# A change to a kernel

A Trainium2 kernel in raw Bass. Each change is traced through the code before it is run; then its result is given, and at the end why.

## The inputs

From the reference program:

~~~python
D_MODEL = 1024
BATCH = 1
SEQ = 256
DEPTH = 2
PLE_DIM = 256
EPS = 1e-6
CHUNK = 64
ROPE_THETA = 10000.0
RET_HEADS = 4
RET_DK = 128
RET_DV = 256
RET_QK = RET_HEADS * RET_DK
RET_V = RET_HEADS * RET_DV
GDN_HEADS = 8
GDN_DK = 128
GDN_DV = 128
GDN_QK = GDN_HEADS * GDN_DK
GDN_V = GDN_HEADS * GDN_DV
GDN_CONV_DIM = 2 * GDN_QK + GDN_V
CONV_WIDTH = 4
D_FF = 2816
N_EXPERTS = 8
TOP_K = 2
D_FF_EXPERT = 1408
N_DENSE = (DEPTH + 1) // 2
N_MOE = DEPTH // 2
OFF_RQ = RET_QK
OFF_RK = OFF_RQ + RET_QK
OFF_RV = OFF_RK + RET_V
OFF_RG = OFF_RV + RET_V
OFF_GQKV = OFF_RG + GDN_CONV_DIM
OFF_GZ = OFF_GQKV + GDN_V
OFF_GA = OFF_GZ + GDN_HEADS
OFF_GB = OFF_GA + GDN_HEADS
OFF_MG_RET = OFF_GB + D_MODEL
D_IN = OFF_MG_RET + D_MODEL
SPLIT_IDX = (OFF_RQ, OFF_RK, OFF_RV, OFF_RG, OFF_GQKV, OFF_GZ, OFF_GA, OFF_GB, OFF_MG_RET)
N_MIXERS = 2
N_A_LAYERS = (DEPTH + 1) // 2
N_B_LAYERS = DEPTH // 2
HG_EXPAND = 128
HG_HEADS = D_MODEL // HG_EXPAND
HG_KDIM = HG_EXPAND
HG_CHUNK = 32
def setup_inputs(seed=0):
    out = dict(first_inputs(seed))
    for name, value in second_inputs(seed + 1).items():
        if name != "x":
            out[name + "_2"] = value
    return out
def setup_inputs(seed=0):
    import zlib
    import numpy as np
    out = dict(_drawn_inputs(seed))
    spreads = {}
    factors = {'norm_ple': 8.0}
    for name, (base, spread) in spreads.items():
        noise = np.random.default_rng([zlib.crc32(name.encode()), seed]).standard_normal(out[name].shape)
        drawn = base * np.exp(spread * noise) if base else spread * noise
        out[name] = jnp.asarray(drawn.astype(out[name].dtype))
    for name, factor in factors.items():
        out[name] = (out[name] * factor).astype(out[name].dtype)
    return out
~~~

## The kernel

This version passes the check below. Parts that the changes do not touch are left out, as marked.

~~~python
from contextlib import ExitStack
import numpy as np
import concourse.bass as bass
from concourse import mybir
F32 = mybir.dt.float32
U32 = mybir.dt.uint32
I32 = mybir.dt.int32
ALU = mybir.AluOpType
ACT = mybir.ActivationFunctionType
AX = mybir.AxisListType.X
P = 128
T = 256
# ... lines 13 to 18 left out
GH = 8
# ... lines 20 to 26 left out
HG_C = 32
# ... lines 28 to 31 left out
def shape_constants():
# ... lines 33 to 49 left out
    for n, d in enumerate(DIL):
# ... lines 51 to 53 left out
        c[f"at{n}"] = np.where(np.concatenate([dg, off, dg], 1), 0.0, NEG).astype(f)
    c["hg"] = ((i[:, None] <= i[None, :]) & (i[:, None] // HG_C == i[None, :] // HG_C)).astype(f)
    c["reset"] = np.tile((np.arange(T) % HG_C != 0).astype(f), (P, 1))
    half = 64
# ... lines 58 to 75 left out
def host_layout(x):
# ... lines 77 to 82 left out
    for l in range(DEPTH):
# ... lines 84 to 89 left out
        b[f"alog{l}"] = np.broadcast_to(x["a_log"][l][None, :], (P, GH))
        b[f"dtb{l}"] = np.broadcast_to(x["dt_bias"][l][None, :], (P, GH))
# ... lines 92 to 99 left out
def build(nc, columns, ins, out, unit_freed):
    ctx = ExitStack()
    with ctx:
# ... lines 103 to 114 left out
        work = sb("work", [P, 26 * 1024])
# ... lines 116 to 149 left out
        act_step, dve_step, pool_step = sem("act_step"), sem("dve_step"), sem("pool_step")
# ... lines 151 to 172 left out
        hg_q, hg_f, hg_lb, hg_ff, hg_ln, hg_b, hg_exp, hg_mul, hg_nat, hg_a, hg_s = (
            sem(n) for n in ("hg_q", "hg_f", "hg_lb", "hg_ff", "hg_ln", "hg_b", "hg_exp", "hg_mul", "hg_nat", "hg_a", "hg_s"))
# ... lines 175 to 199 left out
        def slab_list():
            def wide(name, w, k0, n, c0, c):
                slabs.append((name, w[k0:k0 + n * P, c0:c0 + c].rearrange("(k p) c -> p k c", p=P), n, c))
            def linear(name, w, c0, width, kt=KT):
                for j in range(width // 512):
                    for half in range(kt // 4):
                        wide(name, w, half * 512, 4, c0 + j * 512, 512)
            def quad(name, w, c0):
                for j, half in ((1, 1), (0, 0), (1, 0), (0, 1)):
                    wide(name, w, half * 512, 4, c0 + j * 512, 512)
# ... lines 210 to 237 left out
            for l in range(DEPTH):
                if l % 2 == 0:
                    w = ins["hgrn_w_in_2"][0]
                    linear("hq", w, 0, D)
                    linear("hf", w, D, D)
                    quad("hv", w, 2 * D)
                    quad("hgt", w, 3 * D)
                    linear("ho", ins["hgrn_w_out_2"][0], 0, D)
                else:
                    w = ins["attn_w_in_2"][0]
                    for g in range(3):
                        for j in range(3):
                            linear(f"at{g}{j}", w, (3 * g + j) * D, D)
# ... lines 251 to 277 left out
        PER_E = len(ffn_slabs())
# ... lines 279 to 291 left out
        def tick(s_, by=1):
            ticks[id(s_)] = ticks.get(id(s_), 0) + by
            last[0] = (s_, ticks[id(s_)])
            if s_ is psum_full:
                full_at[current[0]] = last[0]
            return s_
        def take_unit(pe, name, slot=None, held=True):
            if slot is None:
                slot = next_slot[0] % ring_pairs[0]
                next_slot[0] = slot + 1
            slot_of[name], pair_before[name] = slot, holds.get(slot)
            holds[slot] = current[0] = name
            if held and pair_before[name] in freed:
                k_, v_ = freed[pair_before[name]]
                pe.wait_ge(by_name[k_], v_)
            return ps[slot]
        def filled(name):
            full_at[name] = last[0]
        def full(eng, name):
            eng.wait_ge(*full_at[name])
            return ps[slot_of[name]]
        def free(name):
            freed_now[name] = (name_of[id(last[0][0])], last[0][1])
# ... lines 315 to 318 left out
        def dstep(dve, i_):
            steps["dve"] += 1
            i_.then_inc(tick(dve_step), 1)
            dve.wait_ge(dve_step, steps["dve"])
# ... lines 323 to 336 left out
        def linear_t(pe, slab, unit, src=uT, first=None, early=False, between=None, ready=None):
# ... lines 338 to 350 left out
            filled(unit)
        def linear_t_tile(pe, acc, w, half, m, src, first=None):
            for k in range(4):
                if first is not None:
                    u_wait(pe, first, half * 4 + k)
                mm = pe.matmul(acc[:, m * T:(m + 1) * T], w[:, k, m * P:(m + 1) * P],
                               src[:, half * 4 + k, :], start=(half == 0 and k == 0 and m % 2 == 0),
                               stop=(half == 1 and k == 3), skip_group_check=True)
            return mm
        def linear_n(pe, slab, unit, src=uT, halves=2):
# ... lines 361 to 368 left out
            filled(unit)
# ... lines 370 to 376 left out
        def quad_pe(pe, slab, natural, src=uT, sums=tq, sums_ready=None, first=None, s1=None, before_last=None):
# ... lines 378 to 381 left out
            at = {q: n + extra[0] + i for i, q in enumerate(("A22", "A11", "A21", "A12"))}
            u1 = take_unit(pe, f"{slab}1")
            u0 = take_unit(pe, f"{slab}0")
            quad_at[slab] = (at, u0, u1, s1, first is not None)
# ... lines 386 to 389 left out
            def weights(q):
                return ring[:, at[q] % R, :].rearrange("p (k c) -> p k c", c=512)
            def product(what, acc, w, x, start, u0_=None, free_slab=False):
                if natural:
                    for k in range(4):
                        if u0_ is not None:
                            u_wait(pe, first, u0_ + k)
                        mm = pe.matmul(acc, x[:, k, :], w[:, k, :], start=(start and k == 0), stop=True, skip_group_check=True)
                        if free_slab and k == 0:
                            mm.then_inc(tick(slab_used), 1)
                else:
                    for m in range(4):
                        for k in range(4):
                            if u0_ is not None and m == 0:
                                u_wait(pe, first, u0_ + k)
                            mm = pe.matmul(acc[:, m * P:(m + 1) * P], w[:, k, m * P:(m + 1) * P], x[:, k, :],
                                           start=(start and m == 0 and k == 0), stop=True, skip_group_check=True)
# ... lines 407 to 412 left out
            for what in order:
                if what == "P4":
                    if sums_ready is not None:
                        pe.wait_ge(tq_ready, sums_ready)
                    slab_wait(pe, at["A22"])
                    product(what, d, weights("A22"), T4, True)
                elif what == "P1":
                    slab_wait(pe, at["A11"])
                    product(what, a, weights("A11"), B11, True, None if first is None else 0)
                elif what == "P2":
                    slab_wait(pe, at["A12"])
# ... lines 424 to 449 left out
        def quad_snaps(act, slab, snaps, which=("P4", "P1", "P5", "P6")):
# ... lines 451 to 460 left out
        def quad_sums_dve(dve, slab, part):
            Q = quad_no[slab]
            at, _, _, s1, _ = quad_at[slab]
            A22, A11, A21, A12 = (ring[:, at[q] % R, :] for q in ("A22", "A11", "A21", "A12"))
            if part == 0:
                if s1 is None:
                    phase_wait(dve, slab, "P4")
                slab_wait(dve, at["A22"])
                slab_wait(dve, at["A21"])
                dve.tensor_tensor(A22 if s1 is None else s1, A21, A22, ALU.add).then_inc(tick(q_sum), 1)
            elif part == 1:
                slab_wait(dve, at["A11"])
# ... lines 473 to 478 left out
            else:
                phase_wait(dve, slab, "P2")
                slab_wait(dve, at["A12"])
# ... lines 482 to 556 left out
        def sum_pe(pe, name):
# ... lines 558 to 560 left out
            for t in range(TT):
                pe.matmul(acc[:, t:t + 1], sq_acc[:, t * P:(t + 1) * P], ones[:, 0:1], start=(t == 0), stop=False,
                          skip_group_check=True)
            pe.wait_ge(sq_done, 4 * n + 4)
            for t in range(TT):
                mm = pe.matmul(acc[:, t:t + 1], sqb[:, 7, t * P:(t + 1) * P], ones[:, 0:1], start=False, stop=True,
                               skip_group_check=True)
# ... lines 568 to 604 left out
        def halves_pe(pe, name, src, lo_ready, lo_n, slab, unit, dst, early=False):
# ... lines 606 to 608 left out
            def part(j, half):
# ... lines 610 to 616 left out
                if half:
                    filled(f"{unit}{j}")
# ... lines 619 to 711 left out
        def rope_pool(pool, n, dst, cos):
            pool.wait_ge(rope_in, n + 1)
            pool.tensor_tensor(dst.rearrange("p (a t) -> p a t", a=4), rope_x[n % 2].rearrange("p (a t) -> p a t", a=4),
                               cos.unsqueeze(1).broadcast_to([P, 4, T]), ALU.mult).then_inc(tick(rope_cos), 1)
        def rope_dve(dve, n, dst, sin, half, scale=None):
# ... lines 717 to 719 left out
            for a in (0, half):
                b = half - a
                i_ = dve.tensor_tensor(rope_tmp[a:a + half].rearrange("p (a t) -> p a t", a=4),
                                       rope_x[n % 2][b:b + half].rearrange("p (a t) -> p a t", a=4),
                                       sin[b:b + half].unsqueeze(1).broadcast_to([half, 4, T]), ALU.mult)
# ... lines 725 to 727 left out
            if scale is not None:
                dstep(dve, i_)
                d4 = dst.rearrange("p (a t) -> p a t", a=4)
                i_ = dve.tensor_tensor(d4, d4, scale.unsqueeze(1).broadcast_to([P, 4, T]), ALU.mult)
# ... lines 732 to 796 left out
        def mixer_tail_pe(pe, l):
# ... lines 798 to 817 left out
            for t in range(TT):
                acc = take_unit(pe, f"v{l}{t}")
                for n in range(GH):
# ... lines 821 to 825 left out
            pe.matmul(acc[:, 0:GH], triu, g0, start=True, stop=True)
            pe.matmul(acc[:, GH:2 * GH], ones, g0, start=True, stop=False)
            mm = pe.matmul(acc[:, GH:2 * GH], triu, g1, start=False, stop=True)
# ... lines 829 to 840 left out
        def beside_pe(pe, l, i):
# ... lines 842 to 853 left out
            if m == 3:
                mm.then_inc(tick(slab_used), 1)
                filled(unit)
        def solve_pe(pe, l, half):
            def spread(n):
                i = l * GH + n
# ... lines 860 to 866 left out
            def gram(n):
                i = l * GH + n
# ... lines 869 to 931 left out
            for i in range(HALF):
                c = slice(i * P, (i + 1) * P)
                c2 = slice(512 + i * P, 512 + (i + 1) * P)
# ... lines 935 to 938 left out
        def mixer_act(act, l):
# ... lines 940 to 983 left out
            for half in range(2):
                s = 2 * l + half
                for n in range(half * HALF, half * HALF + HALF):
                    i = l * GH + n
# ... lines 988 to 1005 left out
            turn_lo_act(act, f"ogdn{l}", oT, col(f"gdn_gn{l}").broadcast_to([P, KT]))
# ... lines 1007 to 1030 left out
        def mixer_dve(dve, l):
# ... lines 1032 to 1115 left out
            dve.tensor_tensor(g2(gx), ga, col(f"dtb{l}").unsqueeze(1).broadcast_to([P, TT, GH]), ALU.add).then_inc(tick(ab_x), 1)
# ... lines 1117 to 1122 left out
            i_ = dve.scalar_tensor_tensor(gbeta[:, :, 0:2].rearrange("p c t -> p t c"), g2(gx), -1.0,
                                     nea.unsqueeze(1).broadcast_to([P, TT, GH]), ALU.mult, ALU.mult)
# ... lines 1125 to 1130 left out
            for t in range(TT):
                unit = f"v{l}{t}"
                acc = full(dve, unit)
                i_ = dve.tensor_tensor(vb[:, t, :].rearrange("p (n c) -> p n c", c=P), acc[:, :].rearrange("p (n c) -> p n c", c=P),
                                       gbeta[:, :, 2 + t].unsqueeze(2).broadcast_to([P, GH, P]), ALU.mult)
# ... lines 1136 to 1144 left out
            turn_hi_dve(dve, f"ogdn{l}", oT, col(f"gdn_gn{l}").broadcast_to([P, KT]))
# ... lines 1146 to 1189 left out
        def solve_dve(dve, l, half):
            s = 2 * l + half
            h0 = half * HALF
            def decay(n):
# ... lines 1194 to 1197 left out
                dve.tensor_scalar(d[:, T:384], acc[:, P:T], gcn[:, GH + n:GH + n + 1], 0.0, ALU.subtract, ALU.min).then_inc(tick(dec_arg), 1)
# ... lines 1199 to 1201 left out
            for n in range(h0, h0 + HALF):
# ... lines 1203 to 1206 left out
                dve.wait_ge(dec_mask, 2 * (l * GH + n) + 2)
# ... lines 1208 to 1213 left out
            idb = ident.unsqueeze(1).broadcast_to([P, 8, P])
# ... lines 1215 to 1245 left out
        def head_norm_dve(dve, n, unit, gated, hsqr):
# ... lines 1247 to 1251 left out
            i_ = dve.tensor_tensor(hsqr.rearrange("p (n c) -> p n c", c=P), acc[:, :].rearrange("p (n c) -> p n c", c=P),
                                   hrs[:, 0:8].unsqueeze(2).broadcast_to([P, 8, P]), ALU.mult)
# ... lines 1254 to 1260 left out
        def mixer_pool(pool, l):
# ... lines 1262 to 1270 left out
            def spread(n):
                if l * GH + n >= 2:
                    pool.wait_ge(kb_out, l * GH + n - 1)
                pool.tensor_copy(bc[n % 2], gbeta[:, n, :].unsqueeze(2).broadcast_to([P, 4, P])).then_inc(tick(ab_bc), 1)
            spread(0)
            for half in range(2):
                s = 2 * l + half
                h0 = half * HALF
                for n in range(h0, h0 + HALF):
                    i = l * GH + n
# ... lines 1281 to 1287 left out
                pool.wait_ge(a_out, 2 * (l * GH + h0 + HALF))
                for lev in range(7):
# ... lines 1290 to 1293 left out
                    m = col(f"mg{lev}").unsqueeze(1).broadcast_to([P, HALF, P])
# ... lines 1295 to 1304 left out
        N_WIDE = 3
# ... lines 1306 to 1324 left out
        def quad_up_pe(pe, name, e, g):
            G, n, w = QUAD0[name] + 3 * e + g, GROUPS[g], GROUPS[g] * P
            at = quad_slabs(name, e, g)
# ... lines 1328 to 1334 left out
            def product(acc, weights, x, start, u0=None, freed_slabs=0):
                for m in range(n):
                    for k in range(4):
                        if u0 is not None and m == 0:
                            u_wait(pe, name, u0 + k)
                        mm = pe.matmul(acc[:, m * P:(m + 1) * P], weights[:, k, m * P:(m + 1) * P], x[:, k, :],
                                       start=(start and m == 0 and k == 0), stop=True, skip_group_check=True)
# ... lines 1342 to 1344 left out
            for what in quad_order(name, e, g):
                if what == "P1":
                    if not first:
                        pe.wait_ge(quad_out, QUADS * G - 1)
                    slab_wait(pe, at["g0"])
                    product(a, slab_view(at["g0"], w), lo[0], True, 0 if first else None)
                elif what == "P2":
                    slab_wait(pe, at["g1"])
                    product(b, slab_view(at["g1"], w), hi[0], True, 4 if first else None)
                elif what == "P4":
                    if first:
                        pe.wait_ge(t_sum, 1 + [f for f, _ in FFNS].index(name))
                    slab_wait(pe, at["u1"])
                    product(d, slab_view(at["u1"], w), T4, True)
# ... lines 1359 to 1385 left out
        def sums_dve(dve, name, e, g, part):
            G, n = QUAD0[name] + 3 * e + g, 4 * GROUPS[g] * P
            at = quad_slabs(name, e, g)
            S1, S2, S3, S4 = (s_[:, 0:n] for s_ in w_sums)
            A11, A21, A22, A12 = (ring[:, at[q] % R, 0:n] for q in ("g0", "u0", "u1", "g1"))
            if part == 0:
                if e + g:
                    dve.wait_ge(up_phase, C_PHASES * (G - 1) + 5)
                slab_wait(dve, at["u0"])
                slab_wait(dve, at["u1"])
                dstep(dve, dve.tensor_tensor(S1, A21, A22, ALU.add))
                slab_wait(dve, at["g0"])
                dve.tensor_tensor(S2, S1, A11, ALU.subtract).then_inc(tick(w_sum), 1)
            else:
# ... lines 1400 to 1402 left out
                slab_wait(dve, at["g1"])
# ... lines 1404 to 1417 left out
        def quad_up_dve(dve, name, e, g, before_last=None):
# ... lines 1419 to 1440 left out
            if name == "ffn1":
                dstep(dve, dve.tensor_tensor(sil[:, 0:n * T], sil[:, 0:n * T], both_t[:, 0:n * T], ALU.mult))
                i_ = dve.tensor_tensor(hid[g][:, 0:n, :], sil[:, 0:n * T].rearrange("p (a t) -> p a t", t=T),
                                       gateb[:, e:e + 1, :].broadcast_to([P, n, T]), ALU.mult)
# ... lines 1445 to 1459 left out
        def down_pe(pe, name, e, g, last):
# ... lines 1461 to 1464 left out
            for i, t0 in enumerate(range(0, GROUPS[g], 2)):
# ... lines 1466 to 1469 left out
                for k in range(k_n):
                    for n in range(KT):
                        mm = pe.matmul(bank[2 + n // 4][:, n % 4 * T:(n % 4 + 1) * T], w[:, k, n * P:(n + 1) * P],
                                       hid[g][:, t0 + k, :], start=False, stop=True, skip_group_check=True)
# ... lines 1474 to 1565 left out
        def moe_pe(pe):
# ... lines 1567 to 1632 left out
            at = [n0 + N_WIDE * PER_E]
            def next_slab(w, k):
                m = at[0]
                at[0] += 1
                pe.wait_ge(slab_in[m % R], 16 * (m // R + 1))
                return ring[:, m % R, 0:k * w].rearrange("p (k c) -> p k c", c=w)
            def up_picked(i, g, col0):
                c, tiles = CAPS[i], GROUPS[g]
                acc = bank[0][:, col0:col0 + 512]
                for half in range(2):
                    w = next_slab(tiles * P, 4)
                    for m in range(tiles):
                        for k in range(4):
                            mm = pe.matmul(acc[:, m * c:(m + 1) * c], w[:, k, m * P:(m + 1) * P],
                                           picked[:, half * 4 + k, OFFS[i]:OFFS[i] + c],
                                           start=(half == 0 and k == 0 and m == 0),
                                           stop=(half == 1 and k == 3), skip_group_check=True)
# ... lines 1650 to 1676 left out
            def put_back(i):
# ... lines 1678 to 1680 left out
                for n in range(KT):
                    mm = pe.matmul(bank[2 + n // 4][:, n % 4 * T:(n % 4 + 1) * T], y_rows[i % 2][0:c, n * P:(n + 1) * P],
                                   put[0:c, i, :], start=False, stop=True, skip_group_check=True)
# ... lines 1684 to 1707 left out
        def moe_act(act):
# ... lines 1709 to 1712 left out
            for t in range(TT):
                c = slice(t * 8, t * 8 + 8)
# ... lines 1715 to 1744 left out
        def moe_dve(dve):
# ... lines 1746 to 1755 left out
            other, own = l2.unsqueeze(2).broadcast_to(full4), l2.unsqueeze(3).broadcast_to(full4)
            dve.tensor_tensor(four(gt4), other, own, ALU.is_gt)
            dstep(dve, dve.tensor_tensor(four(eq4), other, own, ALU.is_equal))
            low = col("low").rearrange("p (r e) -> p r e", e=EXPERTS).unsqueeze(1).broadcast_to(full4)
# ... lines 1760 to 1768 left out
            for t in range(TT):
                c = slice(t * 8, t * 8 + 8)
# ... lines 1771 to 1776 left out
            dstep(dve, dve.tensor_tensor(cmp8, key.unsqueeze(1).broadcast_to(full3), key.unsqueeze(2).broadcast_to(full3), ALU.is_gt))
            dstep(dve, dve.tensor_reduce(rank8, cmp8, AX, ALU.add))
            dstep(dve, dve.tensor_tensor(oh8, rank8.unsqueeze(1).broadcast_to(full3),
                                         col("order", 0, 8).unsqueeze(2).broadcast_to(full3), ALU.is_equal))
            dstep(dve, dve.tensor_tensor(ix8, oh8, col("order", 0, 8).unsqueeze(1).broadcast_to(full3), ALU.mult))
            dstep(dve, dve.tensor_reduce(ixs, ix8, AX, ALU.add))
            dve.tensor_copy(by_rank, ixs).then_inc(tick(rt_idx), 1)
            oh4 = oh8.unsqueeze(1).broadcast_to(full4)
            per_e = lambda x: x.rearrange("p (t e) -> p t e", t=TT).unsqueeze(2).broadcast_to(full4)
# ... lines 1786 to 1802 left out
            for i, c in enumerate(CAPS):
                r = N_WIDE + i
                for t in range(TT):
                    s = slice(OFFS[i], OFFS[i] + c)
# ... lines 1807 to 1836 left out
        def moe_pool(pool):
            stat_pool(pool, "ffn1")
            pool.wait_ge(rt_l, 1)
            pool.tensor_copy(gbc, pg[:, :, 0:N_WIDE].unsqueeze(3).broadcast_to([P, TT, N_WIDE, P])).then_inc(tick(gate_b), 1)
        plb = [area(0, 2048), plb1]
        plg = area(16, 2048).rearrange("p (k t) -> p k t", t=T)
        def ple_product_pe(pe, l):
            w = take_slab(pe, f"ple{l}")
            pT = take_slab(pe, f"pT{l}")
            for j in range(2):
                acc = take_unit(pe, f"ple{l}{j}")
                for m in range(4):
                    for k in range(2):
                        mm = pe.matmul(acc[:, m * T:(m + 1) * T], w[:, k, (4 * j + m) * P:(4 * j + m + 1) * P], pT[:, k, :],
                                       start=(k == 0 and m % 2 == 0), stop=(k == 1), skip_group_check=True)
# ... lines 1852 to 1855 left out
                filled(f"ple{l}{j}")
# ... lines 1857 to 1897 left out
        def ple_dve(dve, l):
# ... lines 1899 to 1904 left out
            dve.tensor_tensor(plg[:, 0:4, :], acc[:, :].rearrange("p (k t) -> p k t", t=T),
                              rbs.unsqueeze(1).broadcast_to([P, 4, T]), ALU.mult).then_inc(tick(plg_raw), 1)
            free(f"plg{l}0")
            dve.wait_ge(ple_out, 2 * l + 2)
            for i, (a, b) in enumerate(PARTS):
                c = slice(a * T, b * T)
# ... lines 1911 to 1949 left out
            for dst, c, g in ((gmix, 8, 0), (grow, 16, 1), (gmix2, 32, 2), (grow2, 40, 3)):
                i_ = dve.scalar_tensor_tensor(dst, mod[:, c:c + 8], 1.0, col(f"ng{l}{g}"), ALU.add, ALU.mult)
            i_.then_inc(tick(mod_out), 1)
            dve.wait_ge(mod_out, l + 1)
        yg = area(4, 2048).rearrange("p (k t) -> p k t", t=T)
        def post_act(act, name, units, vec):
            def acc_of(i):
                unit = units[PARTS[i][0] // 4]
                if i == 1:
                    act.wait_ge(*bank_at[unit])
                    return ps[slot_of[unit]]
                return full(act, unit)
            def square(i):
                a, b = PARTS[i]
                sq_act(act, name, i, acc_of(i)[:, (a % 4) * T:(a % 4 + b - a) * T])
            def scaled(i):
                acc = ps[slot_of[units[PARTS[i][0] // 4]]]
                for k in range(*PARTS[i]):
                    i_ = act.activation(yg[:, k, :], acc[:, k % 4 * T:(k % 4 + 1) * T], ACT.Identity, scale=vec[:, k:k + 1])
                i_.then_inc(tick(y_out), 1)
            square(0)
            scaled(0)
            free(units[0])
            square(1)
            scaled(1)
            square(2)
            square(3)
            scaled(2)
            scaled(3)
            free(units[1])
        def post_dve(dve, name, following):
            for i in range(3):
                sq_dve(dve, name, i)
            rb = stat_dve(dve, name)
            base = 4 * ["spost0", "spostf0", "spost1", "spostf1"].index(name)
            for i, (a, b) in enumerate(PARTS):
                c = slice(a * T, b * T)
                dve.wait_ge(y_out, base + i + 1)
                i_ = dve.tensor_tensor(yg[:, a:b, :], yg[:, a:b, :], rb.unsqueeze(1).broadcast_to([P, b - a, T]), ALU.mult)
                dstep(dve, i_)
                if i == 3:
                    free(f"rb{name}")
                dve.tensor_tensor(flat8(h)[:, c], flat8(h)[:, c], flat8(yg)[:, c], ALU.add).then_inc(tick(h_new), 1)
            if following is not None:
                for i in range(3):
                    sq_dve(dve, following, i)
        NC = T // HG_C
        hq = area(0, 2048).rearrange("p (k t) -> p k t", t=T)
        hk = area(2, 2048).rearrange("p (k t) -> p k t", t=T)
        hf = area(4, 2048).rearrange("p (k t) -> p k t", t=T)
        hv = area(6, 2048).rearrange("p (t d) -> p t d", t=TT)
        hg = area(8, 2048).rearrange("p (t d) -> p t d", t=TT)
        ki = area(10, 2048).rearrange("p (k t) -> p k t", t=T)
        ke = area(12, 2048).rearrange("p (k t) -> p k t", t=T)
        hb = area(14, 2048).rearrange("p (k t) -> p k t", t=T)
        kn = area(16, 2048).rearrange("p (t d) -> p t d", t=TT)
        aT = area(18, 2048).rearrange("p (t n c) -> p t n c", t=TT, c=P)
        S = [area(k, 1024).rearrange("p (n c) -> p n c", c=P) for k in (20, 2, 3, 4, 5, 14, 15, 21)]
        s_tmp = area(22, 1024).rearrange("p (n c) -> p n c", c=P)
        hsq2 = area(23, 1024)
        lasts = small_tile(GH * NC).rearrange("p (n c) -> p n c", c=NC)
        def hgrn_pe(pe):
            stat_pe(pe, "smix0")
            for j in range(2):
                linear_t(pe, "hq", f"hq{j}", first=None if j else "smix0")
            for j in range(2):
                linear_t(pe, "hf", f"hf{j}")
            quad_pe(pe, "hv", True, sums_ready=TQ_AT["smix0"])
            quad_pe(pe, "hgt", True)
            pe.wait_ge(hg_mul, 6)
            for t in range(TT):
                acc = take_unit(pe, f"kn{t}")
                for n in range(GH):
                    mm = pe.transpose(acc[:, n * P:(n + 1) * P], ke[:, n, t * P:(t + 1) * P], ident)
                mm.then_inc(tick(psum_full), 1)
            for t in range(TT):
                acc = take_unit(pe, f"ha{t}")
                for n in range(GH):
                    c = slice(t * P, (t + 1) * P)
                    mm = pe.matmul(acc[:, n * P:(n + 1) * P], ki[:, n, c], hq[:, n, c], start=True, stop=True)
# ... lines 2030 to 2066 stand in the diff
            pe.wait_ge(t_by_act, turned("so0"))
            for j in range(2):
                linear_t(pe, "ho", f"wo{j}", oT, early=bool(j))
            stat_pe(pe, "spost0")
        def hgrn_act(act):
            norm_act(act, "smix0", mod[:, 0:8])
            flat = lambda x, j: x[:, 4 * j:4 * j + 4, :].rearrange("p a t -> p (a t)")
            for j in range(2):
                unit = f"hq{j}"
                act.activation(flat(hq, j), full(act, unit)[:, :], ACT.Silu).then_inc(tick(hg_q), 1)
                free(unit)
            for j in range(2):
                unit = f"hf{j}"
                acc = full(act, unit)
                act.activation(flat(hf, j), acc[:, :], ACT.Sigmoid).then_inc(tick(hg_f), 1)
                act.activation(flat(hk, j), acc[:, :], ACT.Sigmoid, scale=-1.0).then_inc(tick(hg_f), 1)
                free(unit)
            quad_snaps(act, "hv", snap_buffers(20), ("P4", "P1"))
            for j in range(2):
                act.wait_ge(hg_ff, j + 1)
                act.activation(flat(hf, j), flat(hf, j), ACT.Ln).then_inc(tick(hg_ln), 1)
            quad_snaps(act, "hv", snap_buffers(20), ("P5", "P6"))
            for j in range(2):
                act.wait_ge(hg_b, 2 * j + 1)
                act.activation(flat(hf, j), flat(hb, j), ACT.Exp).then_inc(tick(hg_exp), 1)
                act.activation(flat(ki, j), flat(hb, j), ACT.Exp, scale=-1.0).then_inc(tick(hg_exp), 1)
                act.wait_ge(hg_b, 2 * j + 2)
                act.activation(flat(ke, j), flat(ke, j), ACT.Exp).then_inc(tick(hg_exp), 1)
            quad_snaps(act, "hgt", snap_buffers(20))
            quad_done(act, "hgt")
            act.activation(hg, hg, ACT.Silu).then_inc(tick(hg_gt), 1)
            for t in range(TT):
                act.activation(kn[:, t, :], full(act, f"kn{t}")[:, :], ACT.Copy).then_inc(tick(hg_nat), 1)
                free(f"kn{t}")
            for t in range(TT):
                act_sq = full(act, f"ho{t}")
                if t:
                    act.wait_ge(hn_gated, 1)
                act.activation(hsq2, act_sq[:, :], ACT.Square).then_inc(tick(hn_sq), 1)
            turn_act(act, "so0", oT, col("hgng"))
            post_act(act, "spost0", ["wo0", "wo1"], grow)
        def hgrn_dve(dve):
            norm_dve(dve, "smix0", gmix, mod[:, 0:8])
            dve.wait_ge(hg_lb, 2)
            dstep(dve, dve.reciprocal(lbr, lbe))
            dstep(dve, dve.tensor_tensor(lbr, lbe, lbr, ALU.mult))
            dstep(dve, dve.tensor_tensor(lbs, lbr, lbr, ALU.subtract))
            dstep(dve, dve.tensor_scalar(oml, lbs, -1.0, 1.0, ALU.mult, ALU.add))
            flat = lambda x, j: x[:, 4 * j:4 * j + 4, :].rearrange("p a t -> p (a t)")
            dve.memset(aT.rearrange("p t n c -> p (t n c)"), 0.0)
            token_quad_dve(dve, "smix0")
            for j in range(2):
                if j:
                    quad_sums_dve(dve, "hv", 0)
                dve.wait_ge(hg_f, 2 * j + 2)
                for n in range(4 * j, 4 * j + 4):
                    dve.tensor_scalar(hf[:, n, :], hf[:, n, :], oml[:, n:n + 1], lbs[:, n:n + 1], ALU.mult, ALU.add)
                    i_ = dve.tensor_scalar(hk[:, n, :], hk[:, n, :], oml[:, n:n + 1], None, ALU.mult)
                i_.then_inc(tick(hg_ff), 1)
            for part in (1, 2, 3):
                quad_sums_dve(dve, "hv", part)
            quad_add_dve(dve, "hv", "11", snap_buffers(20), hv)
            for j in range(2):
                dve.wait_ge(hg_ln, j + 1)
                for n in range(4 * j, 4 * j + 4):
                    i_ = dve.tensor_tensor_scan(hb[:, n, :], col("reset"), hf[:, n, :], 0.0, ALU.mult, ALU.add)
                i_.then_inc(tick(hg_b), 1)
                dve.wait_ge(hg_b, 2 * j + 1)
                bj = hb[:, 4 * j:4 * j + 4, :].rearrange("p n (c s) -> p (n c) s", s=HG_C)
                dve.tensor_tensor(ke[:, 4 * j:4 * j + 4, :].rearrange("p n (c s) -> p (n c) s", s=HG_C),
                                  bj[:, :, HG_C - 1:HG_C].broadcast_to([P, 4 * NC, HG_C]), bj, ALU.subtract).then_inc(tick(hg_b), 1)
            for which in ("12", "21", "22"):
                quad_add_dve(dve, "hv", which, snap_buffers(20), hv)
            dve.wait_ge(q_out, 4 * (quad_no["hv"] + 1))
            dve.nop().then_inc(tick(hg_v), 1)
            for part in range(4):
                quad_sums_dve(dve, "hgt", part)
            for j in range(2):
                dve.wait_ge(hg_exp, 3 * j + 1)
                dve.wait_ge(hg_q, j + 1)
                dve.tensor_copy(lasts[:, 4 * j:4 * j + 4, :], hf[:, 4 * j:4 * j + 4, :].rearrange("p n (c s) -> p n c s", s=HG_C)[:, :, :, HG_C - 1])
                dve.tensor_tensor(flat(hq, j), flat(hq, j), flat(hf, j), ALU.mult).then_inc(tick(hg_mul), 1)
                dve.wait_ge(hg_exp, 3 * j + 2)
                dve.tensor_tensor(flat(ki, j), flat(ki, j), flat(hk, j), ALU.mult).then_inc(tick(hg_mul), 1)
                dve.wait_ge(hg_exp, 3 * j + 3)
                dve.tensor_tensor(flat(ke, j), flat(ke, j), flat(hk, j), ALU.mult).then_inc(tick(hg_mul), 1)
            for which in ("11", "12", "21", "22"):
                quad_add_dve(dve, "hgt", which, snap_buffers(20), hg)
            for t in range(TT):
                unit = f"ha{t}"
                acc = full(dve, unit)
# ... lines 2158 to 2178 stand in the diff
            dve.nop().then_inc(tick(nat_ready), 1)
            turn_dve(dve, "so0", oT, col("hgng"))
            for part in range(2):
                sums_dve(dve, "sffn0", 0, 0, part)
            post_dve(dve, "spost0", "sffn0")
        PAIRS = GH // 2
        cos2, sin2 = area(24, T), area(24.25, T)
        ang, kf = area(24.5, T), area(24.75, T)
        posi = kf.bitcast(I32)
        aq, ak = ([area(6 * (g % 2) + o, 2048).rearrange("p (k t) -> p k t", t=T) for g in range(3)] for o in (0, 2))
        av = [area(6 * (g % 2) + 4, 2048).rearrange("p (t d) -> p t d", t=TT) for g in range(3)]
        ao = [area(12 + 2 * g, 2048).rearrange("p (t d) -> p t d", t=TT) for g in range(3)]
        xf_ = xn.rearrange("p t d -> p (t d)")
        nmx, zs, lse, rz, wg = (xf_[:, 1536 + 48 * k:1584 + 48 * k] for k in range(5))
        mx3, wsum = (xf_[:, 1792 + 16 * k:1808 + 16 * k] for k in range(2))
        ss = [area(18, 768).rearrange("p (n c) -> p n c", n=2), area(21, 768).rearrange("p (n c) -> p n c", n=2)]
        pt = [xf_[:, 768 * k:768 * (k + 1)].rearrange("p (n c) -> p n c", n=2) for k in range(2)]
        def attention_order():
            lin = []
            for g in range(3):
                chunks = [("lin", g, j) for j in range(6)]
                seq = [chunks[0]]
                for j in range(1, 5):
                    seq += [chunks[j], ("rope", g, j - 1)]
                seq.append(chunks[5])
                lin.append(seq)
            steps_ = [("s", 0), ("s", 1), ("t", 0), ("s", 2), ("t", 1), ("o", 0), ("s", 3), ("t", 2), ("o", 1), ("t", 3), ("o", 2), ("o", 3)]
            seq = list(lin[0])
            for g in range(3):
                nxt = list(lin[g + 1]) if g < 2 else []
                for i, (w, pr) in enumerate(steps_):
                    seq.append((w, g, pr))
                    if nxt:
                        seq.append(nxt.pop(0))
                seq += nxt
            return seq
        AT_SEQ = attention_order()
        ROPE0 = 2 * DEPTH
        def chunk_dst(g, j):
            return (aq, aq, ak, ak)[j][g][:, 4 * (j % 2):4 * (j % 2) + 4, :].rearrange("p a t -> p (a t)")
        def attn_pe(pe):
            stat_pe(pe, "smix1")
            for what, g, j in AT_SEQ:
                i = g * PAIRS + j
                if what == "lin":
                    if j < 4:
                        linear_t(pe, f"at{g}{j // 2}", f"al{g}{j}", first="smix1" if g == 0 and j == 0 else None)
                    else:
                        linear_n(pe, f"at{g}{j // 2}", f"al{g}{j}")
                elif what == "rope":
                    continue
                elif what == "s":
                    pe.wait_ge(rope_out, ROPE0 + 4 * g + 4)
                    acc = take_unit(pe, f"as{g}{j}")
                    for n in range(2):
                        q, k = aq[g][:, 2 * j + n, :], ak[g][:, 2 * j + n, :]
                        pe.matmul(acc[:, n * 512:n * 512 + P], q[:, 0:P], k[:, 0:P], start=True, stop=True)
                        mm = pe.matmul(acc[:, n * 512 + P:n * 512 + 384], q[:, P:T], k, start=True, stop=True)
                    mm.then_inc(tick(psum_full), 1)
                elif what == "t":
                    pe.wait_ge(at_p, i + 1)
                    acc = take_unit(pe, f"aw{g}{j}")
                    for n in range(2):
                        for b in range(3):
                            mm = pe.transpose(acc[:, n * 512 + b * P:n * 512 + (b + 1) * P], ss[j % 2][:, n, b * P:(b + 1) * P], ident)
                    mm.then_inc(tick(psum_full), 1)
                else:
                    pe.wait_ge(at_t, i + 1)
                    pe.wait_ge(at_v, 2 * g + 2)
                    acc = take_unit(pe, f"ao{g}{j}")
                    for n in range(2):
                        p_ = pt[j % 2][:, n, :]
                        v = av[g][:, :, (2 * j + n) * P:(2 * j + n + 1) * P]
                        c, c2 = slice(n * P, (n + 1) * P), slice(512 + n * P, 512 + (n + 1) * P)
                        pe.matmul(acc[:, c], p_[:, 0:P], v[:, 0, :], start=True, stop=True)
                        pe.matmul(acc[:, c2], p_[:, P:T], v[:, 0, :], start=True, stop=False)
                        mm = pe.matmul(acc[:, c2], p_[:, T:384], v[:, 1, :], start=False, stop=True)
                    mm.then_inc(tick(psum_full), 1)
            turn_pe(pe, "so1", ao[0])
            pe.wait_ge(t_by_dve, turned("so1"))
# ... lines 2259 to 2301 left out
        def attn_dve(dve):
# ... lines 2303 to 2317 left out
            for what, g, j in AT_SEQ:
                if what == "rope":
                    rope_dve(dve, ROPE0 + 4 * g + j, chunk_dst(g, j), sin2, 32)
                elif what == "s":
# ... lines 2322 to 2326 left out
                    m = col(f"at{g}").unsqueeze(1).broadcast_to([P, 2, 384])
# ... lines 2328 to 2334 left out
                elif what == "o":
# ... lines 2336 to 2342 left out
                    dve.tensor_tensor(dst, src, w4(rz[:, c:c + 4]).broadcast_to([P, TT, 2, P]), ALU.mult).then_inc(tick(at_o), 1)
# ... lines 2344 to 2349 left out
            dve.tensor_tensor(g3(wg), g3(lse), mx3.unsqueeze(1).broadcast_to([P, 3, 16]), ALU.subtract).then_inc(tick(at_part), 1)
# ... lines 2351 to 2354 left out
            dstep(dve, dve.tensor_tensor(g3(wg), g3(wg), wsum.unsqueeze(1).broadcast_to([P, 3, 16]), ALU.mult))
            for g in range(3):
                o = ao[g].rearrange("p t (n c) -> p t n c", c=P)
                i_ = dve.tensor_tensor(o, o, w4(wg[:, g * 16:(g + 1) * 16]).broadcast_to([P, TT, GH, P]), ALU.mult)
# ... lines 2359 to 2501 left out
def layout(inputs):
    x = {k: np.asarray(v) for k, v in inputs.items()}
    blocks = host_layout(x)
    columns, at = {}, 0
    for k, v in blocks.items():
        columns[k] = (at, v.shape[1])
        at += v.shape[1]
# ... lines 2509 to 2512 left out
    arrays["crow"] = np.ascontiguousarray(np.broadcast_to(x["c_2"], (P, D)))
# ... lines 2514 to 2517 left out
    arrays["pos"] = np.ascontiguousarray(np.broadcast_to(x["positions_2"], (P, T)))
# ... lines 2519 to 2534 left out
~~~

## The check

Each version is built for the chip and then run in the instruction-level simulator with its race detector on. The run must end, and the outputs must be finite and agree with the reference within bounds. A version can fail by a data race, a semaphore race, a deadlock, NaN or inf, wrong values, a read of memory that it has not written, or a refusal by the build. The simulator fills memory that was never written with NaN and refuses most reads of bytes that still belong to an earlier tile.

## Change 1, to the kernel above

~~~diff
--- before.py
+++ after.py
@@ -2030,37 +2030,43 @@
                 mm.then_inc(tick(psum_full), 1)
             pe.wait_ge(hg_nat, 2)
             pe.wait_ge(hg_v, 1)
-            def grow_state(c):
-                t, r = c // 4, HG_C * (c % 4)
-                acc_u = take_unit(pe, f"hu{c}", 2 + c % 2)
-                for n in range(GH):
-                    mm = pe.matmul(acc_u[:, n * P:(n + 1) * P], kn[r:r + HG_C, t, n * P:(n + 1) * P],
-                                   hv[r:r + HG_C, t, n * P:(n + 1) * P], start=True, stop=True, tile_position=(r, 0))
+            def grow_states(c0, c1, half):
+                acc_u = [take_unit(pe, f"hu{c}{half}", 2 + (c - c0) // 2) for c in range(c0, c1, 2)]
+                for n in range(4):
+                    for c in range(c0, c1):
+                        t, r, m = c // 4, HG_C * (c % 4), 4 * half + n
+                        at = 512 * ((c - c0) % 2) + n * P
+                        mm = pe.matmul(acc_u[(c - c0) // 2][:, at:at + P], kn[r:r + HG_C, t, m * P:(m + 1) * P],
+                                       hv[r:r + HG_C, t, m * P:(m + 1) * P], start=True, stop=True, tile_position=(r, 0))
                 mm.then_inc(tick(psum_full), 1)
+                for c in range(c0, c1, 2):
+                    filled(f"hu{c}{half}")
             def within(t):
                 pe.wait_ge(hg_a, t + 1)
                 acc = take_unit(pe, f"ho{t}", t)
                 for n in range(GH):
                     pe.matmul(acc[:, n * P:(n + 1) * P], aT[:, t, n, :], hv[:, t, n * P:(n + 1) * P],
                               start=(n % 4 == 0), stop=True, skip_group_check=True)
-            def across(c):
-                t, r = c // 4, HG_C * (c % 4)
+            def across(c0, c1):
+                t = c0 // 4
                 acc = ps[slot_of[f"ho{t}"]]
-                pe.wait_ge(hg_s, c)
+                pe.wait_ge(hg_s, 7 * c1 // 4)
                 for n in range(GH):
-                    mm = pe.matmul(acc[r:r + HG_C, n * P:(n + 1) * P], hq[:, n, c * HG_C:(c + 1) * HG_C],
-                                   S[c][:, n, :], start=False, stop=True, skip_group_check=True, tile_position=(0, r))
-                if c % 4 == 3:
+                    for c in range(c0, c1):
+                        r = HG_C * (c % 4)
+                        mm = pe.matmul(acc[r:r + HG_C, n * P:(n + 1) * P], hq[:, n, c * HG_C:(c + 1) * HG_C],
+                                       S[c][:, n, :], start=False, stop=True, skip_group_check=True, tile_position=(0, r))
+                if c1 % 4 == 0:
                     current[0] = f"ho{t}"
                     mm.then_inc(tick(psum_full), 1)
             within(0)
-            grow_state(0)
-            grow_state(1)
+            grow_states(0, 4, 0)
+            grow_states(0, 4, 1)
             within(1)
-            for c in range(1, NC):
-                across(c)
-                if c + 1 < NC - 1:
-                    grow_state(c + 1)
+            across(1, 4)
+            grow_states(4, 7, 0)
+            grow_states(4, 7, 1)
+            across(4, 8)
             next_slot[0] = 2
             turn_pe(pe, "so0", hg)
             pe.wait_ge(t_by_dve, turned("so0"))
@@ -2158,21 +2164,26 @@
                 m = col("hg").bitcast(U32).unsqueeze(1).broadcast_to([P, GH, P])
                 dve.copy_predicated(aT[:, t], m, acc[:, :].rearrange("p (n c) -> p n c", c=P)).then_inc(tick(hg_a), 1)
                 free(unit)
-            def state(c):
-                unit = f"hu{c}"
-                acc = full(dve, unit)
-                v = acc[:, :].rearrange("p (n c) -> p n c", c=P)
+            def state(c, half):
+                unit = f"hu{c - c % 2}{half}"
+                at = 512 * (c % 4 % 2)
+                heads = slice(4 * half, 4 * half + 4)
+                v = full(dve, unit)[:, at:at + 512].rearrange("p (n c) -> p n c", c=P)
                 if c == 0:
-                    dve.tensor_copy(S[1], v).then_inc(tick(hg_s), 1)
+                    dve.tensor_copy(S[1][:, heads, :], v).then_inc(tick(hg_s), 1)
+                else:
+                    dstep(dve, dve.tensor_tensor(s_tmp[:, heads, :], S[c][:, heads, :],
+                                                 lasts[:, heads, c:c + 1].broadcast_to([P, 4, P]), ALU.mult))
+                    dve.tensor_tensor(S[c + 1][:, heads, :], s_tmp[:, heads, :], v, ALU.add).then_inc(tick(hg_s), 1)
+                if c % 2 or c == NC - 2:
                     free(unit)
-                    dve.wait_ge(hg_s, 1)
-                    return
-                dstep(dve, dve.tensor_tensor(s_tmp, S[c], lasts[:, :, c:c + 1].broadcast_to([P, GH, P]), ALU.mult))
-                dve.tensor_tensor(S[c + 1], s_tmp, v, ALU.add).then_inc(tick(hg_s), 1)
-                free(unit)
-                dve.wait_ge(hg_s, c + 1)
-            for c in range(NC - 1):
-                state(c)
+                dve.wait_ge(hg_s, hg_n[0] + 1)
+                hg_n[0] += 1
+            hg_n = [0]
+            for c0, c1 in ((0, 4), (4, NC - 1)):
+                for half in range(2):
+                    for c in range(c0, c1):
+                        state(c, half)
             head_norm_dve(dve, 4, "ho0", hg[:, 0, :].rearrange("p (n c) -> p n c", c=P), hsq2)
             dve.nop().then_inc(tick(hn_gated), 1)
             head_norm_dve(dve, 5, "ho1", hg[:, 1, :].rearrange("p (n c) -> p n c", c=P), hsq2)
~~~

### Trace

**Step 1. Hunks in order.**
- PE `grow_state(c)` becomes `grow_states(c0, c1, half)`. It takes units `hu{c}{half}` for even c, in slots 2 and 3, with four heads per call. Chunks are interleaved, and there is one `psum_full` increment plus `filled` for each unit.
- PE `across(c)` becomes `across(c0, c1)`. It has one wait on `hg_s` at `7 * c1 // 4`, and chunks are interleaved inside each head.
- The PE call order becomes within 0, states 0-3 in two halves, within 1, across 1-3, states 4-6 in two halves, across 4-7.
- DVE `state(c, half)` reads half a unit and writes half the heads of `S[c+1]` and `s_tmp`. It has a running count `hg_n`, and `free` once per unit.

**Step 2. Which bank does each chunk's matmul write?** A unit spans 1024 fp32 columns (the attention code indexes `512 + ...`), so it is two banks. With c0=0:
- c=0 goes to slot 2, columns 0-511, r=0.
- c=1 goes to slot 2, columns 512-1023, r=32.
- c=2 goes to slot 3, low bank, r=64.
- c=3 goes to slot 3, high bank, r=96.

The Trainium skill's PSUM page says different row tiles may not access one bank at the same time. The interleaving puts four row tiles in flight, but each has its own bank. For c0=4, `(c-c0)//2` and `(c-c0)%2` give c=4, 5, 6 the banks of c=0, 1, 2, again with r=0, 32, 64. A bank therefore keeps its row tile across halves and groups too, and no two row tiles meet in a bank.

**Step 3. `start=True` on every head.** Each start clears the bank's written bits and leaves the data. Heads n=0..3 use disjoint 128-column ranges of one bank (`at = 512*... + n*P`, last end 512 or 1024). Nothing accumulates there, so the clears are harmless. Operands are `kn[r:r+HG_C, t, ...]` and `hv[r:r+HG_C, t, ...]`, both starting at r, as `tile_position=(r, 0)` requires. For c=6: t=1, r=64. For half=1, m runs 4..7 and reaches column 1024, which is the end of `kn`'s d axis.

**Step 4. Does the single increment cover both units?** The increment sits on the last matmul (n=3, c=c1-1). The skill's TensorE page says matmuls start and end in program order, row tiles included, so all earlier ones are done. `tick(psum_full)` sets `full_at` for `current[0]`, which is the last unit taken (`hu20`). The loop `filled(f"hu{c}{half}")` then gives both `hu00` and `hu20` the same pair, because `last[0]` is still that tick. For (4,7) the names are `hu40, hu60` and `hu41, hu61`. DVE asks for `hu{c - c % 2}{half}`: c=5, half 1 gives `hu41`, and c=6 gives `hu60` or `hu61`. All of these exist and no two names collide.

**Step 5. DVE column choice.** DVE uses `at = 512 * (c % 4 % 2)`, giving 0, 512, 0, 512 for c=0..3 and 0, 512, 0 for c=4..6. PE used `(c-c0)%2` with c0 in {0, 4}, giving the same values. `v` is [P, 4, 128], matching `S[1][:, heads, :]`. PE column n holds head 4*half+n, and `heads` starts at 4*half. The contents agree.

**Step 6. The `hg_s` sequence by hand.** DVE order is (0..3, half 0), (0..3, half 1), (4..6, half 0), (4..6, half 1).
- Values 1-4: half 0 of S[1]..S[4].
- Values 5-8: half 1 of S[1]..S[4].
- Values 9-11: half 0 of S[5]..S[7].
- Values 12-14: half 1 of S[5]..S[7].

`across(1, 4)` waits for 28//4 = 7. At 7, S[3] half 1 is written, and S[1], S[2] came earlier. `across(4, 8)` waits for 56//4 = 14, when S[4]..S[7] are whole. Only DVE increments `hg_s` in the printed code, one at a time, so the threshold has one meaning. The final `wait_ge(hg_s, hg_n[0] + 1)` in `state` runs 1..14. `hg_n = [0]` is bound before the first call.

**Step 7. Could DVE read stale data from its own earlier op?** The DVE page says program order alone is not enough. For c=1, half 0, S[1] half 0 was written by the call that ended with the wait at 1. `s_tmp` is written under `dstep`, which waits, and is then read. The next `s_tmp` write follows the wait on the reading instruction. At c=4, half 0, S[4] half 0 came at value 4, long since waited on. At half 1, c=0 starts a fresh chain on other heads. `lasts[:, heads, c:c+1]` is [P, 4, 1], broadcast to [P, 4, P]. It was filled before the `hg_mul` increments, and DVE runs many waits between those and the first read. This holds.

**Step 8. When is a PSUM slot reused?** `free(unit)` comes right after the `hg_s` tick, before the wait, so `last[0]` is `hg_s`. It fires at c=1 (2), c=3 (4), then 6 and 8, c=5 (10), c=6 by `c == NC - 2` (11), then 13 and 14. In every case both banks of the slot have been read. `grow_states(0, 4, 1)` calls `take_unit` for slots 2 and 3 before any matmul, so it waits for 2 and 4. `grow_states(4, 7, 0)` waits for 6 and 8, and half 1 waits for 10 and 11. Can c=0's free be missed? Unit `hu00` is freed only at c=1, after both reads. PE never writes a bank that DVE is reading.

**Step 9. Circular wait?** PE's half 1 needs `hg_s` 4, which DVE reaches from half 0 alone. DVE's half 1 needs `psum_full` of half 1. `within(1)` needs `hg_a` 2, which DVE increments before any state. `across(1, 4)` needs 7, from half 1, already issued. `grow_states(4, 7, 0)` needs 8, which DVE reaches with no further PE work. The second group repeats this, ending at 14. ACT's `hn_gated` wait comes from DVE after all states, and PE does not wait on ACT inside this block. No cycle.

**Step 10. `across` into the `ho` banks.** `within(0)` with `start=(n % 4 == 0)` clears and writes all 512 columns of each bank on 128 partitions, and `across` adds with `start=False`. Its tiles are (0, r): full rows, different column quadrants. The skill allows column tiles on disjoint partitions of one bank at once. Bits are set per quadrant and column, so every add lands on written data. `across(1, 4)` uses t=0 and `across(4, 8)` uses t=1. Both have `c1 % 4 == 0`, so `current[0]` becomes `ho0` or `ho1` and full is recorded on the last matmul. Chunk 0 correctly has no across. ACT and DVE read slot 0 only after that, while PE works in slots 1-3.

**Step 11. SBUF overlaps.** S[1]..S[7] keep their areas (2, 3, 4, 5, 14, 15, 21), and their first writes keep their place in DVE order, after the last reads of `hk`, `hf`, `hb`. `hsq2` is area 23 and `s_tmp` is area 22, so ACT's early Square on `ho0` does not touch the states still to come. Each S slice is written once, so PE's reads of S[1..3] meet no later write.

**Step 12. The tail.** `next_slot[0] = 2` stands, and `turn_pe` then finds `hu41` and `hu61` as previous holders, freed at 13 and 14. `turn_pe`'s body is left out, as is any other use of `hg_s`.

**Step 13. Weighing.** No fault was found. The riskiest new access is four row tiles writing PSUM together. It is closed by `at = 512 * ((c - c0) % 2) + n * P` with slot `(c - c0) // 2`, one bank per row tile. The next riskiest is reuse of slots 2 and 3 between halves, closed by the `free(unit)` at odd c or c=6. The forecast is that the version passes.

Verdict before the run: it passes the check (chance of passing: 92 in 100).

### Result

The version passed the check. It also gave the right result on a Trainium2 chip.

## Why change 1 passed

A near version failed with a data race:

~~~text
RaceCondition: Single-core race (core 0)
READ(work) without proper synchronization with prior op WRITE(work) which is DVE instruction #1063, but this READ is only synchronized with DVE instructions through #1061.
Prior Instruction I-13205 : DVE TensorTensor wait:S[dve_step]>=189 out=[dt.float32@work_set+4608:[[26624, 128], [1, 512]]] in=[dt.float32@work_set+23040:[[26624, 128], [1, 512]], dt.float32@ps3_set:[[1024, 128], [1, 512]]] op=AluOpType.add  update:S[hg_s]++1
[cut]
~~~

From that version to this one:

~~~diff
--- before.py
+++ after.py
@@ -2051,5 +2051,5 @@
                 t = c0 // 4
                 acc = ps[slot_of[f"ho{t}"]]
-                pe.wait_ge(hg_s, 2 * c1 - 2)
+                pe.wait_ge(hg_s, 7 * c1 // 4)
                 for n in range(GH):
                     for c in range(c0, c1):
~~~

The easiest place to break is the PE wait in front of the state reads. DVE now increments `hg_s` per chunk and half: the first group's half 0 gives 1 to 4, and its half 1 gives 5 (S[1]), 6 (S[2]), 7 (S[3]) and 8 (S[4]). `across(1, 4)` reads all heads of S[1] to S[3], so it needs 7, and `across(4, 8)` needs 14. `pe.wait_ge(hg_s, 7 * c1 // 4)` gives 28//4 = 7 and 56//4 = 14.

The near version's `2 * c1 - 2` gives 6 and 14, so only the first call is short, by one. The message names that write: a DVE add with output `work_set+4608`, 512 wide. S[3] is area 4, so its half 1 starts at 4096 + 512 = 4608. The input at 23040 is `s_tmp` area 22 plus 512, and the low bank of `ps3_set` is c=2. Its `hg_s` increment is the seventh. The reader is likely an `across(1, 4)` matmul; the message does not print it.

The rule comes from the code's increment order and the message: a wait must reach the count of the last write it covers. The row-tile part holds because each row tile keeps its own bank, so no two of them access one bank at the same time, which the PSUM page rules out.

The trace in hindsight. The forecast was right. Step 6 decided it: its hand count of 1 to 14 puts S[3] half 1 at 7, the very increment that the near version's wait missed. Step 7 closes `lasts` loosely with "many waits"; the printed order is tighter, since PE waits `hg_mul` 6 before filling the `ha` units and DVE waits for those units before any state. Step 12 leaves `turn_pe` open as unprinted, and step 6 limits itself to the printed increments of `hg_s`. The simulator pass settles both doubts for that check, and the chip run gave the right result.

To carry over. When a state update is split into halves and several reads are merged under one semaphore wait, number every increment in issue order and check that the threshold reaches the last half of the last chunk read.
